# A change to a kernel

A Trainium2 kernel in raw Bass for eight cores. Each change is traced through the code before it is run; then its result is given, and at the end why.

## The inputs

From the reference program:

~~~python
D_MODEL = 4096
BATCH = 4
SEQ = 4096
DEPTH = 1
MEM_LEN = 256
MIX_WIDTH = D_MODEL
GROUP_DIM = 128
CONV_WIDTH = MIX_WIDTH // 2
SCONV_WIDTH = MIX_WIDTH - CONV_WIDTH
N_CONV_GROUPS = CONV_WIDTH // GROUP_DIM
N_SCONV_HEADS = SCONV_WIDTH // GROUP_DIM
IN_WIDTH = 2 * CONV_WIDTH + 3 * SCONV_WIDTH
CONV_KERNEL = 31
SHORT_KERNEL = 3
FFN_KERNEL = 3
D_FF = ((8 * D_MODEL // 3 + 255) // 256) * 256
N_XATTN_HEADS = 4
XATTN_HEAD_DIM = D_MODEL // N_XATTN_HEADS
EPS = 1e-6
kernel_name = "hybrid_conformer_shortconv_xattn_convffn"
def setup_inputs(seed: int = 0) -> dict:
    key = jax.random.key(seed)
    ks = jax.random.split(key, 24)
    def nrm(k, shape, scale):
        return jax.random.normal(k, shape, jnp.float32) * scale
    def gain(k, shape):
        return 1.0 + 0.02 * jax.random.normal(k, shape, jnp.float32)
    L = DEPTH
    return {
        "x": nrm(ks[0], (BATCH, SEQ, D_MODEL), 1.0),
        "mem": nrm(ks[1], (BATCH, MEM_LEN, D_MODEL), 1.0),
        "g_mix": gain(ks[2], (L, D_MODEL)),
        "w_in": nrm(ks[3], (L, D_MODEL, IN_WIDTH), D_MODEL ** -0.5),
        "conv_a_w": nrm(ks[4], (L, CONV_KERNEL, CONV_WIDTH), CONV_KERNEL ** -0.5),
        "conv_a_b": nrm(ks[5], (L, CONV_WIDTH), 0.02),
        "ln_a_g": gain(ks[6], (L, CONV_WIDTH)),
        "ln_a_b": nrm(ks[7], (L, CONV_WIDTH), 0.02),
        "conv_b_w": nrm(ks[8], (L, SHORT_KERNEL, SCONV_WIDTH), SHORT_KERNEL ** -0.5),
        "w_out": nrm(ks[9], (L, MIX_WIDTH, D_MODEL), MIX_WIDTH ** -0.5),
        "g_xattn": gain(ks[10], (L, D_MODEL)),
        "g_mem": gain(ks[11], (D_MODEL,)),
        "w_q": nrm(ks[12], (L, D_MODEL, D_MODEL), D_MODEL ** -0.5),
        "w_k": nrm(ks[13], (L, D_MODEL, D_MODEL), D_MODEL ** -0.5),
        "w_v": nrm(ks[14], (L, D_MODEL, D_MODEL), D_MODEL ** -0.5),
        "w_o": nrm(ks[15], (L, D_MODEL, D_MODEL), D_MODEL ** -0.5),
        "g_ffn": gain(ks[16], (L, D_MODEL)),
        "w_gate": nrm(ks[17], (L, D_MODEL, D_FF), D_MODEL ** -0.5),
        "w_up": nrm(ks[18], (L, D_MODEL, D_FF), D_MODEL ** -0.5),
        "conv_f_w": nrm(ks[19], (L, FFN_KERNEL, D_FF), FFN_KERNEL ** -0.5),
        "w_down": nrm(ks[20], (L, D_FF, D_MODEL), D_FF ** -0.5),
        "g_final": gain(ks[21], (D_MODEL,)),
    }
~~~

## The kernel

This version passes the check below. Parts that the changes do not touch are left out, as marked.

~~~python
import numpy as np
from collections import deque
from contextlib import ExitStack
import concourse.bass as bass
import concourse.mybir as mybir
from concourse.bass_utils import run_bass_kernel_spmd
F32 = mybir.dt.float32
BF16 = mybir.dt.bfloat16
ALU = mybir.AluOpType
AF = mybir.ActivationFunctionType
AX = mybir.AxisListType
D = 4096
SEQ = 4096
TOK_CORE = 2048
HALO = 32
HT = 1024
MEM = 256
INW = 10240
DFF = 11008
FC = 86
EPS = 1e-6
NW = 6
AW = 1058
NSLOT = 130
DP = [(0, 16), (16, 16), (32, 12), (44, 16), (60, 16), (76, 10)]
P_GMIX, P_GX, P_GF, P_GFIN, P_GMEM = 0, 32, 64, 96, 128
# ... lines 27 to 30 left out
P_CBW = P_LNB + 16
P_CFW = P_CBW + 48
P_MASK = P_CFW + FC * 3
P_EPS = P_MASK + 1
NPAR = P_EPS + 1
class T:
    __slots__ = ("name", "w", "r", "dsem", "dcount")
    def __init__(self, name):
        self.name = name
        self.w = None
        self.r = {}
        self.dsem = None
        self.dcount = 0
# ... lines 44 to 49 left out
class Prog:
# ... lines 51 to 72 left out
    def op(self, en, fn, reads=(), writes=()):
# ... lines 74 to 76 left out
        ev = (en, eng.count)
        eng.ops.append(("op", fn, waits, None))
# ... lines 79 to 85 left out
    def dma(self, en, out, in_, semT, reads=(), writes=()):
        eng = self.engs[en]
        waits = self._deps(eng, reads, writes)
        if semT.dsem is None:
            semT.dsem = "d%d" % len(self.dsems)
            self.dsems.append(semT.dsem)
        semT.dcount += 1
        ev = (semT.dsem, 16 * semT.dcount)
        def fn(e):
            i = e.dma_start(out=out, in_=in_)
            return i, i
        eng.ops.append(("dma", fn, waits, semT.dsem))
# ... lines 98 to 104 left out
    def wait_all(self, en, tiles):
        eng = self.engs[en]
        waits = self._deps(eng, [], tiles)
        eng.ops.append(("wait", None, waits, None))
    def emit(self, nc, es):
        sems = {}
        for n in list(self.engs) + self.dsems:
# ... lines 112 to 115 left out
        def make(en):
            eng = self.engs[en]
            def body(e):
                for kind, fn, waits, sig in eng.ops:
# ... lines 120 to 123 left out
                    if kind == "dma" or len(waits) == 0:
# ... lines 125 to 127 left out
                    else:
# ... lines 129 to 131 left out
                        first._wait_ge(sems[waits[0][0]], waits[0][1])
# ... lines 133 to 140 left out
class BG:
# ... lines 142 to 145 left out
    def run(self, budget):
        while self.q and budget > 0:
            cost, fn = self.q.popleft()
            fn()
            budget -= cost
    def drain(self):
        self.run(1e9)
def build():
    nc = bass.Bass("TRN2", target_bir_lowering=False)
# ... lines 155 to 161 stand in the diff
    w_out = din("w_out", [32, 128, 4096])
    w_qt = din("w_q", [4, 16, 128, 2048])
    w_k = din("w_k", [32, 128, 4096])
    w_v = din("w_v", [32, 128, 4096])
    w_o = din("w_o", [4, 16, 128, 2048])
    w_gate = din("w_gate", [FC, 128, 4096])
    w_up = din("w_up", [FC, 128, 4096])
    w_down = din("w_down", [32, 128, FC * 128])
# ... lines 170 to 176 stand in the diff
    vt_scr = scrd("vt_scr", [4, 128, 8 * MEM], BF16)
    g_scr = scrd("g_scr", [2, 128, 64 * MEM], BF16)
    vw_scr = scrd("vw_scr", [16, 128, 8 * 256], BF16)
    pg = Prog()
    es = ExitStack()
    es.enter_context(nc.allow_low_precision("bf16 matmul operands with fp32 PSUM accumulation"))
# ... lines 183 to 197 stand in the diff
    cbhist = sb("cbhist", [128, 16, 2], F32)
    ghist = sb("ghist", [128, FC, 2], F32)
    misc = sb("misc", [128, 2 * HT + 4], BF16)
    arena = sb("arena", [128, 4, AW], F32)
    yc = sb("yc", [128, HT + 2], F32)
    a3f = sb("a3f", [128, 2304], BF16)
    sm = sb("sm", [128, 36], F32)
    ps = es.enter_context(nc.psum_tensor("ps", [128, 8, 512], F32))
    RT = [[T("R%d_%d" % (i, c)) for c in range(32)] for i in range(2)]
    RgT = [[T("Rg%d_%d" % (i, c)) for c in range(8)] for i in range(2)]
    wT = [T("w%d" % i) for i in range(NW)]
    parT, constT = T("par"), T("const")
    stT = [T("st0"), T("st1")]
    hstT = [T("hst0"), T("hst1")]
    uhT = [T("uh%d" % j) for j in range(16)]
    cbhT = [T("cbh%d" % j) for j in range(16)]
    ghT = [T("gh%d" % j) for j in range(FC)]
    kvoT = [T("kvo0"), T("kvo1")]
    arT = [T("ar%d" % i) for i in range(4)]
    ycT = T("yc")
    sqT, mixoT = T("sq"), T("mixo")
    smT = T("sm")
    bkT = [T("bk%d" % i) for i in range(8)]
    hD = [[T("hD%d_%d" % (i, c)) for c in range(32)] for i in range(2)]
    mixD = [[T("mixD%d_%d" % (i, c)) for c in range(32)] for i in range(2)]
    fD = [[T("fD%d_%d" % (i, c)) for c in range(FC)] for i in range(2)]
    ktD = [T("ktD%d" % i) for i in range(4)]
    vtD = [T("vtD%d" % i) for i in range(4)]
    gD = [T("gD%d" % i) for i in range(4)]
    vwD = [T("vwD%d" % i) for i in range(16)]
    u_, y_, cb_, sg_ = [arena[:, i, :] for i in range(4)]
    uT, yT, cbT, sgT = arT
    kvo = [misc[:, 0:512], misc[:, 512:1024]]
    sq_ = a3f[:, 0:1056]
    mixo = a3f[:, 1152:2208]
    psf = ps[:, :, :].rearrange("p a b -> p (a b)")
    IN = [(3, 352, 0), (2, 512, 0)]
    ST = [(3, 342, 30), (2, 512, 0)]
# ... lines 236 to 241 stand in the diff
            return [3 * i, 3 * i + 1, 3 * i + 2]
        i = nxt("acc1", 3)
        return [2 * i, 2 * i + 1]
    def av(bk, nb, n):
        return ps[:, bk[0]:bk[0] + nb, 0:n]
    def bT(bk):
        return [bkT[b] for b in bk]
    def v(ap, nb):
        return ap.rearrange("p (b n) -> p b n", b=nb)
    def pc(col):
        return par[:, col:col + 1]
    cnt = {"w": 0, "acc0": 0, "acc1": 0, "kv": 0, "ring": 0, "aux": 0, "tb": 0}
    def nxt(key, n):
        i = cnt.get(key, 0) % n
        cnt[key] = i + 1
        return i
    def act(out, in_, func, reads, writes, **kw):
        def fn(e):
            i = e.activation(out=out, in_=in_, func=func, **kw)
            return i, i
        pg.op("act", fn, reads=reads, writes=writes)
    def tt(out, in0, in1, op, reads, writes):
        def fn(e):
            i = e.tensor_tensor(out=out, in0=in0, in1=in1, op=op)
            return i, i
        pg.op("dve", fn, reads=reads, writes=writes)
    def stt(out, in0, scalar, in1, op0, op1, reads, writes):
        def fn(e):
            i = e.scalar_tensor_tensor(out=out, in0=in0, scalar=scalar, in1=in1, op0=op0, op1=op1)
            return i, i
        pg.op("dve", fn, reads=reads, writes=writes)
    def ts(out, in0, s1, s2, op0, op1, reads, writes):
        def fn(e):
            if s2 is None:
                i = e.tensor_scalar(out=out, in0=in0, scalar1=s1, scalar2=None, op0=op0)
            else:
                i = e.tensor_scalar(out=out, in0=in0, scalar1=s1, scalar2=s2, op0=op0, op1=op1)
            return i, i
        pg.op("dve", fn, reads=reads, writes=writes)
    def recip(out, in_, reads, writes):
        def fn(e):
            i = e.reciprocal(out=out, in_=in_)
            return i, i
        pg.op("dve", fn, reads=reads, writes=writes)
    def mms(lst, reads, writes):
        def fn(e):
            first = last = None
            for (out, lhsT, rhs, s, t) in lst:
                last = e.matmul(out, lhsT=lhsT, rhs=rhs, start=s, stop=t)
                if first is None:
                    first = last
            return first, last
        pg.op("pe", fn, reads=reads, writes=writes)
    def trs(lst, reads, writes):
        def fn(e):
            first = last = None
            for (out, in_, idn) in lst:
                last = e.transpose(out, in_, idn)
                if first is None:
                    first = last
            return first, last
        pg.op("pe", fn, reads=reads, writes=writes)
    def wload(src, n):
# ... lines 305 to 313 stand in the diff
            lst = []
# ... lines 315 to 321 stand in the diff
        return bk
    ring_lists = {}
    busy = set()
    def ring(name):
        lst = ring_lists[name]
        for _ in lst:
            rec = lst[nxt("ring_" + name, len(lst))]
            if rec[2].name not in busy:
                busy.add(rec[2].name)
                return rec
        raise RuntimeError("no free buffer")
    def free(rec):
        busy.discard(rec[2].name)
    e_hst = [(hst[i][:, :], [hstT[i]], hstT[i]) for i in range(2)]
    e_ar = [(arena[:, i, 0:HT + 2], [arT[i]], arT[i]) for i in range(4)]
    e_yc = (yc[:, :], [ycT], ycT)
# ... lines 338 to 357 stand in the diff
        xs = [R[1][:, c, 0:2 * n].bitcast(F32) for c in range(32)]
        for b in range(3):
            for g in range(8):
                pg.dma("sp", R[1][:, 4 * g:4 * g + 4, 0:2 * n].bitcast(F32),
                       xin[4 * g:4 * g + 4, :, b * n:(b + 1) * n].rearrange("c p t -> p c t"),
                       RgT[1][g], writes=RT[1][4 * g:4 * g + 4])
            sqs = [(sq_[:, 0:n], sqT), (mixo[:, 0:n], mixoT)]
# ... lines 365 to 393 stand in the diff
    def kv_unit(wd, dstD, dscr, e_):
        bk, bkt = aux_bank()
# ... lines 396 to 402 stand in the diff
        act(kvo[kb][:, 0:MEM], dst, AF.Copy, bkt, [kvoT[kb]])
        pg.dma("act", dscr[e_ // 8][:, (e_ % 8) * MEM:(e_ % 8 + 1) * MEM], kvo[kb][:, 0:MEM], kvoT[kb],
               reads=(kvoT[kb],), writes=(dstD[e_ // 8],))
    def aux_bank():
        i = 6 + nxt("aux", 2)
        return i, [bkT[i]]
    KT = hst[0][:, 0:HT].bitcast(BF16)
    VT = hst[1][:, 0:HT].bitcast(BF16)
    def g_unit(h, dp):
        if dp == 0:
            pg.dma("sp", KT, kt_scr[h], hstT[0], reads=(ktD[h],), writes=(hstT[0],))
        bk, bkt = aux_bank()
        si = wload(w_qt[h, dp], 2048)
        mms([(ps[:, bk, dd * 256:(dd + 1) * 256], wsl[si][:, (dd * 8 + ec) * 128:(dd * 8 + ec + 1) * 128],
# ... lines 417 to 423 stand in the diff
        if db == 0:
            pg.dma("sp", VT, vt_scr[h], hstT[1], reads=(vtD[h],), writes=(hstT[1],))
        bk, bkt = aux_bank()
        si = wload(w_o[h, db], 2048)
        mms([(ps[:, bk, mc * 256:(mc + 1) * 256], VT[:, ec * MEM + mc * 128:ec * MEM + mc * 128 + 128],
              wsl[si][:, ec * 256:(ec + 1) * 256], ec == 0, ec == 7) for mc in range(2) for ec in range(8)],
            [wT[si], hstT[1]], bkt)
# ... lines 431 to 440 stand in the diff
        bufs = {}
        def load(c):
            rec = ring("in")
            pg.dma("sp", rec[0][:, 0:HT], xin[c][:, HALO + HT:HALO + 2 * HT], rec[2], writes=rec[1])
            bufs[c] = rec
# ... lines 446 to 462 left out
    def norm_items(bg, H, gcol, r, srcs, rname, lead=1):
        bufs = {}
        n, base = NST[H], ST[H][2]
        def load(c):
            rec = ring(rname)
            src, dT = srcs(c)
            pg.dma("sp", rec[0][:, 0:n], src, rec[2], reads=dT, writes=rec[1])
            bufs[c] = rec
        def item(c):
# ... lines 472 to 476 left out
            rec = bufs.pop(c)
            free(rec)
            buf, bT_, _ = rec
            stt(R[r][:, c, base:base + n], buf[:, 0:n], pc(gcol + c), st[H][:, :], ALU.mult, ALU.mult,
# ... lines 481 to 488 stand in the diff
            m = min(4, nk - 4 * g)
            def fn(g=g, m=m):
                pg.dma("sp", R[r][:, 4 * g:4 * g + m, rbase:rbase + n],
                       scr[k0 + 4 * g:k0 + 4 * g + m, :, c0:c0 + n].rearrange("c p t -> p c t"),
                       RgT[r][g], reads=dT[H][k0 + 4 * g:k0 + 4 * g + m], writes=RT[r][4 * g:4 * g + m])
            out.append(fn)
        return out
    fT = [T("f%d" % i) for i in range(NSLOT)]
    fsem = [T("fsem%d" % i) for i in range(24)]
    def inherit(dst, srcs):
        for t in srcs:
            evs = list(t.r.items()) + ([t.w] if t.w is not None else [])
            for sk, val in evs:
                if dst.r.get(sk, 0) < val:
                    dst.r[sk] = val
    def f_loads(b, k0, k1):
        out = []
        k = k0
        while k < k1:
            s0 = (86 * b + k) % NSLOT
            m = min(8, k1 - k, NSLOT - s0)
            def fn(k=k, s0=s0, m=m):
                pg.dma("sp", RR[:, s0 * 512:(s0 + m) * 512], f_scr[b][:, k * 512:(k + m) * 512],
                       fsem[nxt("fsem", 24)], reads=fD[b // 2][k:k + m], writes=fT[s0:s0 + m])
# ... lines 513 to 516 left out
        nb, n, _ = ST[H]
        o = 0 if H == 0 else 2
        bk = acc(H)
# ... lines 520 to 523 left out
        nb, n, _ = ST[H]
# ... lines 525 to 529 left out
        nb, n, _ = ST[H]
        w = nb * n
        bk = acc(H)
        pv = av(bk, nb, n)
        mms([(ps[:, bk[b], 0:n], onesB[:, :], sq_[:, b * n:(b + 1) * n], True, True)
             for b in range(nb)], [sqT, constT], bT(bk))
        act(pv, pv, AF.Ln, [parT], bT(bk), bias=pc(P_EPS))
        act(pv, pv, AF.Exp, [], bT(bk), scale=-0.5)
# ... lines 538 to 552 left out
    def mix_stage(H, slot_hook):
        cq = BG()
        geo = IN[H]
        nb, n, _ = geo
# ... lines 557 to 560 left out
        for j in range(17):
# ... lines 562 to 594 left out
            cq.drain()
# ... lines 596 to 605 left out
            if j >= 1:
                ln_a2(j - 1, H, bl)
            if full:
# ... lines 609 to 763 stand in the diff
    dnbT = []
    for nm, buf, par_t in (("h0", hst[0][:, 0:HT], hstT[0]), ("h1", hst[1][:, 0:HT], hstT[1]),
                           ("mi", misc[:, 0:2 * HT].bitcast(F32), kvoT[0])):
# ... lines 767 to 775 left out
    for i in range(10):
        t = T("kq%d" % i)
        src = yc[:, (i - 8) * 512:(i - 7) * 512] if i >= 8 else arena[:, i // 2, (i % 2) * 512:(i % 2 + 1) * 512]
        keepb.append((src, [t], t))
# ... lines 780 to 786 stand in the diff
        def load(oc):
            rec = ring("dn")
            pg.dma("sp", rec[0], h_scr[oc][:, hb:hb + 512], rec[2], reads=(hD[b // 2][oc],), writes=rec[1])
            bufs[oc] = rec
        def mm(oc, pcs):
# ... lines 792 to 794 left out
            for (k0, m) in pcs:
# ... lines 796 to 803 left out
                mms(lst, [wT[si]] + rd, [bkT[bk]])
        def fini(oc):
            bk = banks[oc]
# ... lines 807 to 813 stand in the diff
        for fn in f_loads(b, 66 if b == 0 else 44, FC):
            fn()
        for oc in range(NF):
            mm(oc, DP[:cut])
        nl = f_loads(b + 1, 0, 44) if b < 3 else []
        for oc in range(32):
            mm(oc, DP[cut:] if oc < NF else DP)
            fini(oc)
            if nl and oc >= NF and oc % 3 == 0:
                nl.pop(0)()
# ... lines 824 to 830 stand in the diff
            return
        for c in range(32):
            buf, bT_, _ = keepb[c]
            stt(buf, buf, pc(P_GFIN + c), stv, ALU.mult, ALU.mult, [svT, parT], bT_)
# ... lines 835 to 841 stand in the diff
            free(rc)
            o = rc[0]
            stt(o, o, pc(P_GFIN + cc), st[b % 2][:, 0:512], ALU.mult, ALU.mult, [stT[b % 2], parT], rc[1])
            pg.dma("sp", out_d[cc][:, b * 512:(b + 1) * 512], o, rc[2], reads=rc[1], writes=(outT[cc],))
        def item(c):
            rec = ring("dn")
# ... lines 848 to 856 left out
    bg0, bgs, bgn = BG(), BG(), BG()
# ... lines 858 to 861 left out
    def hook0(s):
        if s < 8:
            bg0.run(7.0)
        elif s < 50:
            bg0.drain()
# ... lines 867 to 871 left out
        else:
            while kvs:
                kv_unit(*kvs.pop(0))
            bgs.drain()
            bgn.run(3.0 if s % 5 == 4 else 1.3)
    mix_stage(0, hook0)
    bgn.drain()
# ... lines 879 to 884 stand in the diff
            if gvw:
                f, h, i = gvw.pop(0)
                f(h, i)
        if s >= 40 and s % 4 == 0 and ld:
            ld.pop(0)()
    mix_stage(1, hook1)
    while gvw:
        f, h, i = gvw.pop(0)
# ... lines 893 to 934 stand in the diff
        inherit(keepb[22 + i][2], [ycT if i >= 8 else arT[i // 2]])
    bgf = BG()
    for b in range(4):
        dn_stage(b, bgf)
    pg.wait_all("sp", hstT + [ycT] + kvoT + arT + RT[0] + outT + hD[1] + hD[0] + [t for t, _ in dnbT])
# ... lines 940 to 968 left out
def make_in_maps(inp, ncores=8):
    x = np.asarray(inp["x"], np.float32)
    mem = np.asarray(inp["mem"], np.float32)
# ... lines 972 to 980 left out
    pars = [pack_params(small, 0), pack_params(small, 1)]
    maps = []
    for c in range(ncores):
        b, half = c // 2, c % 2
        t0 = half * TOK_CORE
        xi = np.zeros((D, HALO + TOK_CORE), np.float32)
        if half == 0:
            xi[:, HALO:] = x[b, 0:TOK_CORE].T
# ... lines 989 to 995 stand in the diff
def kernel(**inputs):
    key = "full"
# ... lines 998 to 1004 left out
        b, half = c // 2, c % 2
        out[b, half * TOK_CORE:(half + 1) * TOK_CORE] = res.results[c]["out"].reshape(D, TOK_CORE).T
    return out
~~~

## The check

Each version is built for the chip and then run in the instruction-level simulator with its race detector on. The run must end, and the outputs must be finite and agree with the reference within bounds. A version can fail by a data race, a semaphore race, a deadlock, NaN or inf, wrong values, a read of memory that it has not written, or a refusal by the build. The simulator fills memory that was never written with NaN and refuses most reads of bytes that still belong to an earlier tile.

## Change 1, to the kernel above

~~~diff
--- before.py
+++ after.py
@@ -155,7 +155,7 @@
     def din(name, shp):
         return nc.dram_tensor(name, shp, F32, kind="ExternalInput").ap()
     xin = din("xin", [32, 128, HALO + TOK_CORE])
-    memin = din("memin", [32, 128, MEM])
+    memin = din("memin", [16, 128, 2 * MEM])
     par_d = din("params", [128, NPAR])
     id_d = din("ident", [128, 128])
     w_in = din("w_in", [80, 128, 4096])
@@ -170,7 +170,8 @@
     out_d = nc.dram_tensor("out", [32, 128, TOK_CORE], F32, kind="ExternalOutput").ap()
     def scrd(name, shp, dt):
         return nc.dram_tensor(name, shp, dt, kind="Internal").ap()
-    h_scr = scrd("h_scr", [32, 128, 2 + TOK_CORE], F32)
+    h_scr = scrd("h_scr", [32, 128, 64 + TOK_CORE], F32)
+    hx_scr = scrd("hx_scr", [32, 128, HT], BF16)
     mix_scr = scrd("mix_scr", [32, 128, 2 + TOK_CORE], BF16)
     f_scr = scrd("f_scr", [4, 128, FC * 512], BF16)
     kt_scr = scrd("kt_scr", [4, 128, 8 * MEM], BF16)
@@ -183,15 +184,14 @@
     def sb(name, shape, dt):
         return es.enter_context(nc.sbuf_tensor(name, shape, dt))
     NR0 = 32 * (HALO + HT)
-    RR = sb("RR", [128, NSLOT * 512], BF16)
-    R = [RR[:, 0:NR0].rearrange("p (c t) -> p c t", c=32), RR[:, NR0:NSLOT * 512].rearrange("p (c t) -> p c t", c=32)]
+    NR1 = 32 * (HT + 2)
+    RR = sb("RR", [128, NR0 + NR1], BF16)
+    R = [RR[:, 0:NR0].rearrange("p (c t) -> p c t", c=32), RR[:, NR0:NR0 + NR1].rearrange("p (c t) -> p c t", c=32)]
     wsl = [sb("wsl%d" % i, [128, 2048], BF16) for i in range(NW)]
     par = sb("par", [128, NPAR], F32)
     identB = sb("identB", [128, 128], BF16)
     onesB = sb("onesB", [128, 128], BF16)
-    onesBr = sb("onesBr", [128, 128], BF16)
     onesF = sb("onesF", [128, 128], F32)
-    onesR = sb("onesR", [128, 128], F32)
     st = [sb("st0", [128, HT + 2], F32), sb("st1", [128, HT], F32)]
     hst = [sb("hst%d" % i, [128, HT + 2], F32) for i in range(2)]
     uhist = sb("uhist", [128, 16, 30], F32)
@@ -236,6 +236,7 @@
     MN = [(2, 512, 32), (2, 512, 0)]
     NST = [HT + 2, HT]
     HB = [0, HT + 2]
+    HP = [62, HT + 64]
     def acc(H):
         if H == 0:
             i = nxt("acc0", 2)
@@ -305,9 +306,9 @@
         si = nxt("w", NW)
         pg.dma("pool", wsl[si][:, 0:n], src, wT[si], reads=(), writes=(wT[si],))
         return si
-    def chunk(wd, oc, H, r, geo, k0, nk, blocks=None):
+    def chunk(wd, oc, H, r, geo, k0, nk, bk=None):
         nb, n, base = geo
-        bk = acc(H)
+        bk = acc(H) if bk is None else bk
         n0 = (nk + 1) // 2
         for (a, m) in ((0, n0), (n0, nk - n0)):
             si = wload(wd[oc][:, (k0 + a) * 128:(k0 + a + m) * 128], m * 128)
@@ -315,7 +316,7 @@
             for kk in range(m):
                 k = a + kk
                 lw = wsl[si][:, kk * 128:(kk + 1) * 128]
-                for b in (range(nb) if blocks is None else blocks):
+                for b in range(nb):
                     c0 = base + b * n
                     lst.append((ps[:, bk[b], 0:n], lw, R[r][:, k, c0:c0 + n], k == 0, k == nk - 1))
             mms(lst, [wT[si]] + RT[r][a:a + m], bT(bk))
@@ -338,20 +339,19 @@
     e_mi = (misc[:, :].bitcast(F32), kvoT, kvoT[0])
     ring_lists["in"] = e_hst
     ring_lists["att"] = e_hst + [e_yc, e_mi]
+    ring_lists["x1"] = e_hst
     ring_lists["big"] = e_hst + [e_yc, e_mi] + e_ar
     pg.dma("sp", par[:, :], par_d, parT, writes=(parT,))
     pg.dma("sp", yc[:, 0:128], id_d, ycT, writes=(ycT,))
     act(identB[:, :], yc[:, 0:128], AF.Copy, [ycT], [constT])
     def f_init(e):
         e.memset(onesB[:, :], 1.0 / 128.0)
-        e.memset(onesBr[:, :], 1.0 / 4096.0)
-        e.memset(onesF[:, :], 1.0 / 128.0)
         e.memset(cb_[:, 0:2], 0.0)
-        i = e.memset(onesR[:, :], 1.0 / 4096.0)
+        i = e.memset(onesF[:, :], 1.0 / 128.0)
         return i, i
     pg.op("dve", f_init, writes=[constT, cbT])
     def rstd_from(psap, psT, dst, dT):
-        act(dst, psap, AF.Sqrt, psT + [parT], [dT], bias=pc(P_EPS))
+        act(dst, psap, AF.Sqrt, psT + [parT], [dT], bias=pc(P_EPS), scale=1.0 / 32.0)
         recip(dst, dst, [], [dT])
     def start_x():
         n = 352
@@ -365,29 +365,31 @@
             for c in range(32):
                 sb_, sT = sqs[c % 2]
                 act(sb_, xs[c], AF.Square, [RT[1][c]], [sT])
-                mms([(ps[:, 7, 0:n], onesBr[:, :], sb_, c == 0, c == 31)], [sT, constT], [bkT[7]])
+                mms([(ps[:, 7, 0:n], onesB[:, :], sb_, c == 0, c == 31)], [sT, constT], [bkT[7]])
             rd = yc[:, 0:n]
             rstd_from(ps[:, 7, 0:n], [bkT[7]], rd, ycT)
             for c in range(32):
                 stt(R[0][:, c, b * n:(b + 1) * n], xs[c], pc(P_GMIX + c), rd, ALU.mult, ALU.mult,
                     [RT[1][c], ycT, parT], [RT[0][c]])
-    memf = R[1][:, 0:16, :].bitcast(F32).rearrange("p a b -> p (a b)")
-    memn = R[1][:, 16:24, :].rearrange("p a b -> p (a b)")
+    def memf(c):
+        return R[1][:, c // 2, (c % 2) * 512:(c % 2 + 1) * 512].bitcast(F32)
+    def memn(c):
+        return R[1][:, 16 + c // 4, (c % 4) * MEM:(c % 4 + 1) * MEM]
     def mem_items(bg):
         def load():
             for g in range(4):
-                pg.dma("sp", memf[:, g * 2048:(g + 1) * 2048].rearrange("p (c t) -> p c t", t=MEM),
-                       memin[8 * g:8 * g + 8].rearrange("c p t -> p c t"), RgT[1][g],
+                pg.dma("sp", R[1][:, 4 * g:4 * g + 4, 0:1024].bitcast(F32),
+                       memin[4 * g:4 * g + 4].rearrange("c p t -> p c t"), RgT[1][g],
                        writes=RT[1][4 * g:4 * g + 4])
         bg.add(0.1, load)
         def sqs(c):
-            act(sq_[:, 0:MEM], memf[:, c * MEM:(c + 1) * MEM], AF.Square, [RT[1][c // 2]], [sqT])
-            mms([(ps[:, 7, 0:MEM], onesBr[:, :], sq_[:, 0:MEM], c == 0, c == 31)], [sqT, constT], [bkT[7]])
+            act(sq_[:, 0:MEM], memf(c), AF.Square, [RT[1][c // 2]], [sqT])
+            mms([(ps[:, 7, 0:MEM], onesB[:, :], sq_[:, 0:MEM], c == 0, c == 31)], [sqT, constT], [bkT[7]])
         for c in range(32):
             bg.add(0.6, lambda c=c: sqs(c))
         bg.add(2.0, lambda: rstd_from(ps[:, 7, 0:MEM], [bkT[7]], st[1][:, 0:MEM], stT[1]))
         def nm(c):
-            stt(memn[:, c * MEM:(c + 1) * MEM], memf[:, c * MEM:(c + 1) * MEM], pc(P_GMEM + c), st[1][:, 0:MEM],
+            stt(memn(c), memf(c), pc(P_GMEM + c), st[1][:, 0:MEM],
                 ALU.mult, ALU.mult, [RT[1][c // 2], stT[1], parT], [RT[1][16 + c // 4]])
         for c in range(32):
             bg.add(0.45, lambda c=c: nm(c))
@@ -396,7 +398,7 @@
         dst = ps[:, bk, 0:256]
         for kh in range(2):
             si = wload(wd[e_][:, kh * 2048:(kh + 1) * 2048], 2048)
-            mms([(dst, wsl[si][:, kk * 128:(kk + 1) * 128], memn[:, (kh * 16 + kk) * MEM:(kh * 16 + kk + 1) * MEM],
+            mms([(dst, wsl[si][:, kk * 128:(kk + 1) * 128], memn(kh * 16 + kk),
                   kh == 0 and kk == 0, kh == 1 and kk == 15) for kk in range(16)],
                 [wT[si]] + RT[1][16 + kh * 4:20 + kh * 4], bkt)
         kb = nxt("kv", 2)
@@ -417,7 +419,9 @@
               KT[:, ec * MEM:(ec + 1) * MEM], ec == 0, ec == 7) for dd in range(2) for ec in range(8)],
             [wT[si], hstT[0]], bkt)
         kb = nxt("kv", 2)
-        act(kvo[kb], ps[:, bk, :], AF.Copy, bkt, [kvoT[kb]])
+        for dd in range(2):
+            act(kvo[kb][:, dd * 256:(dd + 1) * 256], ps[:, bk, dd * 256:(dd + 1) * 256], AF.Identity, bkt + [parT],
+                [kvoT[kb]], scale=pc(P_GX + 2 * dp + dd))
         pg.dma("act", g_scr[h // 2].rearrange("p (k h m) -> p k h m", h=2, m=MEM)[:, 2 * dp:2 * dp + 2, h % 2, :],
                kvo[kb].rearrange("p (k m) -> p k m", m=MEM), kvoT[kb], reads=(kvoT[kb],), writes=(gD[h],))
     def vw_unit(h, db):
@@ -431,10 +435,10 @@
         kb = nxt("kv", 2)
         act(kvo[kb], ps[:, bk, :], AF.Copy, bkt, [kvoT[kb]])
         pg.dma("act", vw_scr[db][:, h * 512:(h + 1) * 512], kvo[kb], kvoT[kb], reads=(kvoT[kb],), writes=(vwD[db],))
-    def stat_finish(H):
+    def stat_finish(H, bk=None):
         nb, n, _ = ST[H]
-        bk = acc(H)
-        mms([(ps[:, bk[b], 0:n], onesR[:, :], st[H][:, b * n:(b + 1) * n], True, True) for b in range(nb)],
+        bk = acc(H) if bk is None else bk
+        mms([(ps[:, bk[b], 0:n], onesF[:, :], st[H][:, b * n:(b + 1) * n], True, True) for b in range(nb)],
             [stT[H], constT], bT(bk))
         rstd_from(av(bk, nb, n), bT(bk), v(st[H][:, :], nb), stT[H])
     def xstat_items(bg):
@@ -481,8 +485,6 @@
                 bT_ + [stT[H], parT], [RT[r][c]])
         for c in range(32):
             bg.add(1.25, lambda c=c: item(c))
-    def hsrc(H):
-        return lambda c: (h_scr[c][:, HB[H]:HB[H] + NST[H]], [hD[H][c]])
     def load_R(r, scr, dT, H, nk, rbase, c0, n, k0=0):
         out = []
         for g in range((nk + 3) // 4):
@@ -609,155 +611,231 @@
                 conv_items(cq, j, H)
                 slot_hook(5 * j + 4)
         ln_b(15, H)
-    def res_chunk(H, oc, pv, bks, nb, rec, base, stats, first, stv, keep=None, svT=None):
+    def res_chunk(H, oc, pv, bks, nb, rec, base, first, stv, keep=None, svT=None, bf=None):
         svT = stT[H] if svT is None else svT
         buf, bT_, sT = rec
         free(rec)
         w = pv.shape[1] * pv.shape[2]
         o, oT = (buf[:, 0:w], bT_) if keep is None else keep
         tt(v(o, nb), v(buf[:, 0:w], nb), pv, ALU.add, bT_ + bks, oT)
-        if stats:
-            if first:
-                act(stv, o, AF.Square, oT, [svT])
+        if bf is not None:
+            dst, dT, sc = bf
+            if sc is None:
+                act(dst, o, AF.Copy, oT, dT)
             else:
-                act(pv, v(o, nb), AF.Square, oT, bks)
+                act(dst, o, AF.Identity, oT + [parT], dT, scale=sc)
+        if first:
+            act(stv, o, AF.Square, oT, [svT])
+        else:
+            act(pv, v(o, nb), AF.Square, oT, bks)
         if keep is None:
             pg.dma("act", h_scr[oc][:, base:base + w], o, sT, reads=oT, writes=(hD[H][oc],))
-        if stats and not first:
+        if not first:
             tt(v(stv, nb), v(stv, nb), pv, ALU.add, bks, [svT])
-    def out_stage(H, bg, budget, hook=None):
-        bufs = {}
-        geo = ST[H]
-        nb, n, _ = geo
-        def load(oc):
-            rec = ring("big")
+    def xload(H, rname):
+        rec = ring(rname)
+        def go(oc):
             c0 = 30 + HB[H]
             pg.dma("sp", rec[0][:, 0:NST[H]], xin[oc][:, c0:c0 + NST[H]], rec[2], writes=rec[1])
-            bufs[oc] = rec
-        load(0)
-        load(1)
+            return rec
+        return go
+    def hload(H, oc, rec):
+        pg.dma("sp", rec[0][:, 0:NST[H]], h_scr[oc][:, HP[H]:HP[H] + NST[H]], rec[2], reads=(hD[H][oc],),
+               writes=rec[1])
+        return rec
+    def out_stage0():
+        nb, n, _ = ST[0]
+        bufs = {}
+        for q in range(2):
+            bufs[q] = xload(0, "big")(q)
         for oc in range(32):
-            bk = chunk(w_out, oc, H, H, geo, 0, 32)
+            bk = chunk(w_out, oc, 0, 0, ST[0], 0, 32)
             if oc + 2 < 32:
-                load(oc + 2)
-            res_chunk(H, oc, av(bk, nb, n), bT(bk), nb, bufs.pop(oc), HB[H], True, oc == 0, st[H][:, :])
-            bg.run(budget)
-            if hook is not None:
-                hook(oc)
-        stat_finish(H)
+                bufs[oc + 2] = xload(0, "big")(oc + 2)
+            res_chunk(0, oc, av(bk, nb, n), bT(bk), nb, bufs.pop(oc), HP[0], oc == 0, st[0][:, :],
+                      bf=(R[1][:, oc, 0:HT + 2], [RT[1][oc]], None))
+    XB = [5, 6]
+    def out1_units():
+        bufs = {}
+        def unit(oc):
+            if oc == 0:
+                bufs[0] = xload(1, "x1")(0)
+            if oc + 1 < 32:
+                bufs[oc + 1] = xload(1, "x1")(oc + 1)
+            bk = chunk(w_out, oc, 1, 1, ST[1], 0, 32, bk=XB)
+            res_chunk(1, oc, av(bk, 2, 512), bT(bk), 2, bufs.pop(oc), HP[1], oc == 0, st[1][:, :],
+                      bf=(sq_[:, 0:HT], [sqT], None))
+            pg.dma("act", hx_scr[oc], sq_[:, 0:HT], sqT, reads=(sqT,), writes=(hxD[oc],))
+        return [lambda oc=oc: unit(oc) for oc in range(32)]
     P_ = a3f
-    aT2 = [sqT, mixoT]
+    TW = (114, 128)
+    PT_T = ([sqT, mixoT], [sqT])
+    def stat_col(H):
+        tw = TW[H]
+        nt = (9, 8)[H]
+        bk, bkt = aux_bank() if H == 0 else (7, [bkT[7]])
+        mms([(ps[0:tw, bk, 2 * i:2 * i + 2], st[H][:, i * tw:(i + 1) * tw], onesF[:, 0:2], True, True)
+             for i in range(nt)], [stT[H], constT], bkt)
+        rc = sm[0:tw, 24:24 + nt]
+        act(rc, ps[0:tw, bk, 0:2 * nt].rearrange("p (t u) -> p t u", u=2)[:, :, 0], AF.Sqrt, bkt + [parT], [smT],
+            bias=par[0:tw, P_EPS:P_EPS + 1], scale=1.0 / 32.0)
+        recip(rc, rc, [], [smT])
+        ts(rc, rc, 1.0 / 32.0, None, ALU.mult, None, [], [smT])
     def t_unit(H, p, tg):
-        tw = (114, 128)[H]
+        tw = TW[H]
         t0, tn = tg
         w = tn * tw
+        lst, ev = [], []
         for hh in range(2):
             h = 2 * p + hh
             prow = arena[:, h, :].bitcast(BF16)[:, 0:2 * NST[H]].rearrange("p (m t) -> p m t", m=2)
-            b, bt = aux_bank()
-            pb = ps[:, b, :].bitcast(BF16)
-            trs([(pb[:, mc * w + q * tw:mc * w + (q + 1) * tw],
-                  P_[0:tw, (q * 2 + hh) * 256 + mc * 128:(q * 2 + hh) * 256 + mc * 128 + 128], identB[0:tw, 0:tw])
-                 for mc in range(2) for q in range(tn)], aT2 + [constT], bt)
-            act(prow[:, :, t0 * tw:t0 * tw + w], pb[:, 0:2 * w].rearrange("p (m t) -> p m t", m=2), AF.Copy,
-                bt, [arT[h]])
-    def s_stage(H, bg, budget):
-        tw = (114, 128)[H]
-        groups = ((0, 3), (3, 3), (6, 3)) if H == 0 else ((0, 3), (3, 3), (6, 2))
-        base = ST[H][2]
+            b = 6 + hh if H == 0 else 7
+            pb = ps[:, b, :].bitcast(BF16)[:, 0:2 * w] if H == 0 else ps[:, b, :].bitcast(BF16)[:, hh * 512:hh * 512 + 2 * w]
+            lst += [(pb[:, mc * w + q * tw:mc * w + (q + 1) * tw],
+                     P_[0:tw, (q * 2 + hh) * 256 + mc * 128:(q * 2 + hh) * 256 + mc * 128 + 128], identB[0:tw, 0:tw])
+                    for mc in range(2) for q in range(tn)]
+            ev.append((prow[:, :, t0 * tw:t0 * tw + w], pb.rearrange("p (m t) -> p m t", m=2), bkT[b], arT[h]))
+        trs(lst, PT_T[H] + [constT], list(dict.fromkeys(e[2] for e in ev)))
+        for (dst, src, b_, a_) in ev:
+            act(dst, src, AF.Copy, [b_], [a_])
+    def s_unit(H, p, tg, b0, mid=None):
+        tw = TW[H]
+        t0, tn = tg
+        sbk = bkT[b0:b0 + tn]
+        for q in range(8):
+            si = nxt("w", NW)
+            pg.dma("pool", wsl[si][:, :], g_scr[p][:, q * 2048:(q + 1) * 2048], wT[si],
+                   reads=(gD[2 * p], gD[2 * p + 1]), writes=(wT[si],))
+            lst = []
+            for kk in range(4):
+                k = q * 4 + kk
+                for tc in range(tn):
+                    c0 = (t0 + tc) * tw
+                    lst.append((ps[0:tw, b0 + tc, :], R[1][:, k, c0:c0 + tw],
+                                wsl[si][:, kk * 512:(kk + 1) * 512], k == 0, k == 31))
+            mms(lst, [wT[si]] + RT[1][q * 4:q * 4 + 4], sbk)
+            if q == 5 and mid is not None:
+                mid()
+        S3 = ps[0:tw, b0:b0 + tn, :].rearrange("p t (h m) -> p (t h) m", h=2)
+        nt = 2 * tn
+        P3 = P_[0:tw, 0:nt * 256].rearrange("p (t m) -> p t m", m=256)
+        pT = PT_T[H]
+        def fm(e):
+            i = e.reduce_max(out=sm[0:tw, 0:nt], in_=S3, axis=AX.X)
+            return i, i
+        pg.op("dve", fm, reads=sbk, writes=[smT])
+        stt(sm[0:tw, 6:6 + nt].rearrange("p (t h) -> p t h", h=2), sm[0:tw, 0:nt].rearrange("p (t h) -> p t h", h=2),
+            -1.0, sm[0:tw, 24 + t0:24 + t0 + tn].unsqueeze(2).to_broadcast([tw, tn, 2]), ALU.mult, ALU.mult, [], [smT])
+        for i in range(nt):
+            c = 24 + t0 + i // 2
+            act(P3[:, i, :], S3[:, i, :], AF.Exp, sbk + [smT], pT + [smT], bias=sm[0:tw, 6 + i:7 + i],
+                scale=sm[0:tw, c:c + 1], accum_out=sm[0:tw, 12 + i:13 + i])
+        recip(sm[0:tw, 18:18 + nt], sm[0:tw, 12:12 + nt], [], [smT])
+        tt(P3, P3, sm[0:tw, 18:18 + nt].unsqueeze(2).to_broadcast([tw, nt, 256]), ALU.mult, [smT], pT)
+    NPF = 12
+    def pf_rec(i):
+        o = (8 + 2 * i) * 1056
+        return (RR[:, o:o + 2052].bitcast(F32), RT[0][8 + 2 * i:10 + 2 * i], pfT[i])
+    pfT = [T("pf%d" % i) for i in range(NPF)]
+    def s_stage0():
+        stat_col(0)
+        bufs = {i: pf_rec(i) for i in range(NPF)}
         pend = None
-        for ui, (p, tg) in enumerate([(p, tg) for p in range(2) for tg in groups]):
-            t0, tn = tg
-            b0 = 3 * (ui % 2)
-            sbk = bkT[b0:b0 + tn]
-            for q in range(8):
-                si = nxt("w", NW)
-                pg.dma("pool", wsl[si][:, :], g_scr[p][:, q * 2048:(q + 1) * 2048], wT[si],
-                       reads=(gD[2 * p], gD[2 * p + 1]), writes=(wT[si],))
-                lst = []
-                for kk in range(4):
-                    k = q * 4 + kk
-                    for tc in range(tn):
-                        c0 = base + (t0 + tc) * tw
-                        lst.append((ps[0:tw, b0 + tc, :], R[H][:, k, c0:c0 + tw],
-                                    wsl[si][:, kk * 512:(kk + 1) * 512], k == 0, k == 31))
-                mms(lst, [wT[si]] + RT[H][q * 4:q * 4 + 4], sbk)
-                if q == 4 and pend is not None:
-                    t_unit(H, *pend)
-                    pend = None
-                bg.run(budget / 8)
-            S3 = ps[0:tw, b0:b0 + tn, :].rearrange("p t (h m) -> p (t h) m", h=2)
-            nt = 2 * tn
-            P3 = P_[0:tw, 0:nt * 256].rearrange("p (t m) -> p t m", m=256)
-            def fm(e, S3=S3, nt=nt):
-                i = e.reduce_max(out=sm[0:tw, 0:nt], in_=S3, axis=AX.X)
-                return i, i
-            pg.op("dve", fm, reads=sbk, writes=[smT])
-            ts(sm[0:tw, 9:9 + nt], sm[0:tw, 0:nt], -1.0 / 32.0, None, ALU.mult, None, [], [smT])
-            for tc in range(nt):
-                act(P3[:, tc, :], S3[:, tc, :], AF.Exp, sbk + [smT], aT2 + [smT], bias=sm[0:tw, 9 + tc:10 + tc],
-                    scale=1.0 / 32.0, accum_out=sm[0:tw, 18 + tc:19 + tc])
-            recip(sm[0:tw, 27:27 + nt], sm[0:tw, 18:18 + nt], [], [smT])
-            tt(P3, P3, sm[0:tw, 27:27 + nt].unsqueeze(2).to_broadcast([tw, nt, 256]), ALU.mult, [smT], aT2)
+        for ui, (p, tg) in enumerate([(p, tg) for p in range(2) for tg in ((0, 3), (3, 3), (6, 3))]):
+            s_unit(0, p, tg, 3 * (ui % 2), mid=None if pend is None else (lambda a=pend: t_unit(0, *a)))
+            for i in (2 * ui, 2 * ui + 1):
+                hload(0, i, bufs[i])
             pend = (p, tg)
-        return pend
-    def pv_stage(H):
+        t_unit(0, *pend)
+        return bufs
+    vwslot = [0]
+    def pv_mm(H, oc, bk):
+        nb, n, _ = ST[H]
+        if oc % 2 == 0:
+            vwslot[0] = nxt("w", NW) if H == 0 else NW
+            si = vwslot[0]
+            pg.dma("pool" if H == 0 else "sp", vsl[si][:, :], vw_scr[oc // 2], vslT[si], reads=(vwD[oc // 2],),
+                   writes=(vslT[si],))
+        si = vwslot[0]
+        lst = []
+        for i in range(8):
+            lw = vsl[si][:, i * 256 + (oc % 2) * 128:i * 256 + (oc % 2) * 128 + 128]
+            prow = arena[:, i // 2, :].bitcast(BF16)
+            for b in range(nb):
+                c0 = (i % 2) * NST[H] + b * n
+                lst.append((ps[:, bk[b], 0:n], lw, prow[:, c0:c0 + n], i == 0, i == 7))
+        mms(lst, [vslT[si]] + arT, bT(bk))
+    vsl = wsl + [P_[:, 0:2048]]
+    vslT = wT + [sqT]
+    def pv_stage0(bufs, hook):
+        nb, n, _ = ST[0]
+        for oc in range(32):
+            if 12 <= oc + 3 < 32:
+                bufs[oc + 3] = hload(0, oc + 3, ring("att"))
+            bk = acc(0)
+            pv_mm(0, oc, bk)
+            res_chunk(0, oc, av(bk, nb, n), bT(bk), nb, bufs.pop(oc), HP[0], oc == 0, st[0][:, :],
+                      bf=(R[0][:, oc, 30:HT + 32], [RT[0][oc]], pc(P_GF + oc)))
+            hook(oc)
+        stat_finish(0)
+    def att1_units():
+        out = []
+        st_ = {"pend": None}
+        for p in range(2):
+            for t0 in range(0, 8, 2):
+                def su(p=p, t0=t0):
+                    if st_["pend"] is None:
+                        stat_col(1)
+                    else:
+                        t_unit(1, *st_["pend"])
+                    s_unit(1, p, (t0, 2), 5)
+                    st_["pend"] = (p, (t0, 2))
+                out.append(su)
+        out.append(lambda: t_unit(1, *st_["pend"]))
         bufs = {}
-        nb, n, _ = ST[H]
-        def load(oc):
-            rec = ring("att")
-            pg.dma("sp", rec[0][:, 0:NST[H]], h_scr[oc][:, HB[H]:HB[H] + NST[H]], rec[2], reads=(hD[H][oc],),
-                   writes=rec[1])
-            bufs[oc] = rec
-        load(0)
-        load(1)
-        si = None
+        def pvu(oc):
+            if oc == 0:
+                bufs[0] = hload(1, 0, ring("x1"))
+            if oc + 1 < 32:
+                bufs[oc + 1] = hload(1, oc + 1, ring("x1"))
+            pv_mm(1, oc, XB)
+            res_chunk(1, oc, av(XB, 2, 512), bT(XB), 2, bufs.pop(oc), HP[1], oc == 0, st[1][:, :],
+                      bf=(R[1][:, oc, 0:HT], [RT[1][oc]], pc(P_GF + oc)))
         for oc in range(32):
-            if oc % 2 == 0:
-                si = nxt("w", NW)
-                pg.dma("pool", wsl[si][:, :], vw_scr[oc // 2], wT[si], reads=(vwD[oc // 2],), writes=(wT[si],))
-            bk = acc(H)
-            lst = []
-            for i in range(8):
-                lw = wsl[si][:, i * 256 + (oc % 2) * 128:i * 256 + (oc % 2) * 128 + 128]
-                prow = arena[:, i // 2, :].bitcast(BF16)
-                for b in range(nb):
-                    c0 = (i % 2) * NST[H] + b * n
-                    lst.append((ps[:, bk[b], 0:n], lw, prow[:, c0:c0 + n], i == 0, i == 7))
-            mms(lst, [wT[si]] + arT, bT(bk))
-            if oc + 2 < 32:
-                load(oc + 2)
-            res_chunk(H, oc, av(bk, nb, n), bT(bk), nb, bufs.pop(oc), HB[H], True, oc == 0, st[H][:, :])
-        stat_finish(H)
-    GB = [(cb_, cbT), (u_, uT)]
-    GC = [(yc[:, 0:HT], ycT), (y_[:, 0:HT], yT)]
+            out.append(lambda oc=oc: pvu(oc))
+        out.append(lambda: stat_finish(1, XB))
+        return out
+    GB = [(cb_, [cbT]), (u_, [uT])]
+    GC = [(yc[:, 0:HT], [ycT]), (y_[:, 0:HT], [yT])]
     MO = [(sq_[:, 0:HT], sqT), (mixo[:, 0:HT], mixoT)]
-    def gu_stage(H, bg, budget, hook):
+    mif = misc[:, :].bitcast(F32)
+    def gu_stage(H, hook):
         for fc in range(FC):
-            gb, gbT = GB[fc % 2]
-            gc, gcT = GC[fc % 2]
-            mo, moT = MO[fc % 2]
-            geo = ST[H]
-            nb, n, _ = geo
-            bk = chunk(w_gate, fc, H, H, geo, 0, 32)
             if H == 0:
-                act(v(gb[:, 0:HT + 2], nb), av(bk, nb, n), AF.Copy, bT(bk), [gbT])
-                act(gb[:, 0:2], gb[:, 0:2], AF.Identity, [parT], [gbT], scale=pc(P_MASK))
-                act(ghist[:, fc, :], gb[:, HT:HT + 2], AF.Copy, [gbT], [ghT[fc]])
+                gb, gbT, gc, gcT, mo, moT = yc, [ycT], mif[:, 0:HT], kvoT, mixo[:, 0:HT], mixoT
+                bg_, bu_ = [0, 1, 2], [3, 4]
             else:
-                act(gb[:, 0:2], ghist[:, fc, :], AF.Copy, [ghT[fc]], [gbT])
-                act(v(gb[:, 2:2 + HT], nb), av(bk, nb, n), AF.Copy, bT(bk), [gbT])
+                (gb, gbT), (gc, gcT), (mo, moT) = GB[fc % 2], GC[fc % 2], MO[fc % 2]
+                bg_ = bu_ = None
+            nb, n, _ = ST[H]
+            bk = chunk(w_gate, fc, H, H, ST[H], 0, 32, bk=bg_)
+            if H == 0:
+                tt(v(gb[:, 0:HT + 2], nb), v(st[0][:, :], nb), av(bk, nb, n), ALU.mult, [stT[0]] + bT(bk), gbT)
+                act(gb[:, 0:2], gb[:, 0:2], AF.Identity, [parT], gbT, scale=pc(P_MASK))
+                act(ghist[:, fc, :], gb[:, HT:HT + 2], AF.Copy, gbT, [ghT[fc]])
+            else:
+                act(gb[:, 0:2], ghist[:, fc, :], AF.Copy, [ghT[fc]], gbT)
+                tt(v(gb[:, 2:2 + HT], nb), v(st[1][:, :], nb), av(bk, nb, n), ALU.mult, [stT[1]] + bT(bk), gbT)
             col = P_CFW + fc * 3
-            ts(gc, gb[:, 0:HT], pc(col), None, ALU.mult, None, [gbT, parT], [gcT])
+            ts(gc, gb[:, 0:HT], pc(col), None, ALU.mult, None, gbT + [parT], gcT)
             for k in (1, 2):
-                stt(gc, gb[:, k:k + HT], pc(col + k), gc, ALU.mult, ALU.add, [gbT, parT], [gcT])
-            act(gc, gc, AF.Silu, [], [gcT])
-            bg.run(budget)
-            bk = chunk(w_up, fc, H, H, MN[H], 0, 32)
-            tt(v(mo, 2), v(gc, 2), av(bk, 2, 512), ALU.mult, [gcT] + bT(bk), [moT])
+                stt(gc, gb[:, k:k + HT], pc(col + k), gc, ALU.mult, ALU.add, gbT + [parT], gcT)
+            act(gc, gc, AF.Silu, [], gcT)
+            tt(gc, gc, st[H][:, (2 - 2 * H):(2 - 2 * H) + HT], ALU.mult, [stT[H]], gcT)
+            bk = chunk(w_up, fc, H, H, MN[H], 0, 32, bk=bu_)
+            tt(v(mo, 2), v(gc, 2), av(bk, 2, 512), ALU.mult, gcT + bT(bk), [moT])
             pg.dma("sp", f_scr[2 * H:2 * H + 2, :, fc * 512:(fc + 1) * 512].rearrange("b p t -> p b t"), v(mo, 2), moT,
                    reads=(moT,), writes=(fD[H][fc],))
-            bg.run(budget)
             hook(fc)
     outT = [T("o%d" % c) for c in range(32)]
     dnb = []
@@ -780,7 +858,7 @@
     def dn_stage(b, bg):
         last = b == 3
         NF, cut = 5, (4 if b == 0 else 3)
-        hb = 2 + b * 512
+        hb = 64 + b * 512
         stv, svT = st[b % 2][:, 0:512], stT[b % 2]
         bufs = {}
         banks = {}
@@ -807,7 +885,7 @@
             if oc + 3 < 32:
                 load(oc + 3)
             keep = (keepb[oc][0], keepb[oc][1]) if last else None
-            res_chunk(b // 2, oc, ps[:, bk:bk + 1, :], [bkT[bk]], 1, bufs.pop(oc), hb, True, oc == 0, stv,
+            res_chunk(b // 2, oc, ps[:, bk:bk + 1, :], [bkT[bk]], 1, bufs.pop(oc), hb, oc == 0, stv,
                       keep=keep, svT=svT)
         for q in range(3):
             load(q)
@@ -824,7 +902,7 @@
             bg.run(1.3)
         bg.drain()
         bk = nxt("dnb", 8)
-        mms([(ps[:, bk, :], onesR[:, :], stv, True, True)], [svT, constT], [bkT[bk]])
+        mms([(ps[:, bk, :], onesF[:, :], stv, True, True)], [svT, constT], [bkT[bk]])
         rstd_from(ps[:, bk, :], [bkT[bk]], stv, svT)
         if not last:
             fin_items(bg, b)
@@ -835,7 +913,7 @@
             pg.dma("sp" if c % 2 else "act", out_d[c][:, b * 512:(b + 1) * 512], buf, keepb[c][2],
                    reads=bT_, writes=(outT[c],))
     def fin_items(bg, b):
-        hb = 2 + b * 512
+        hb = 64 + b * 512
         bufs = []
         def fin():
             cc, rc = bufs.pop(0)
@@ -879,6 +957,7 @@
     gvw = []
     for h in range(4):
         gvw += [(g_unit, h, i) for i in range(16)] + [(vw_unit, h, i) for i in range(16)]
+    hxD = [T("hx%d" % c) for c in range(32)]
     ld = load_R(0, mix_scr, mixD, 0, 32, 30, 0, HT + 2)
     def hook1(s):
         for _ in range(2 if s % 3 < 2 else 1):
@@ -893,42 +972,35 @@
         f(h, i)
     while ld:
         ld.pop(0)()
+    out_stage0()
+    pre = s_stage0()
     ld = load_R(1, mix_scr, mixD, 1, 32, 0, HT + 2, HT)
-    def hook2(oc):
-        if oc >= 2 and oc % 2 == 0 and ld:
+    def hook_pv(oc):
+        if oc >= 16 and oc % 2 == 0 and ld:
             ld.pop(0)()
-    nobg = BG()
-    out_stage(0, nobg, 0, hook2)
-    bgn = BG()
-    norm_items(bgn, 0, P_GX, 0, hsrc(0), "big", lead=2)
-    out_stage(1, bgn, 1.5)
-    bgn.drain()
-    bgn = BG()
-    norm_items(bgn, 1, P_GX, 1, hsrc(1), "att")
-    pend = s_stage(0, bgn, 6.0)
-    bgn.drain()
-    t_unit(0, *pend)
-    pv_stage(0)
-    bgn = BG()
-    norm_items(bgn, 0, P_GF, 0, hsrc(0), "att")
-    pend = s_stage(1, bgn, 6.0)
-    bgn.drain()
-    t_unit(1, *pend)
-    pv_stage(1)
-    bgn = BG()
-    ring_lists["gu"] = e_hst
-    norm_items(bgn, 1, P_GF, 1, hsrc(1), "gu", lead=1)
-    gu_stage(0, bgn, 1.3, lambda fc: None)
-    bgn.drain()
+    pv_stage0(pre, hook_pv)
+    o1, a1 = out1_units(), att1_units()
+    ldx = load_R(1, hx_scr, [None, hxD], 1, 32, 0, 0, HT)
+    def hook_gu(fc):
+        if fc >= 2 and o1:
+            o1.pop(0)()
+            if not o1:
+                for fn in ldx:
+                    fn()
+        elif fc >= 37 and a1:
+            a1.pop(0)()
+    gu_stage(0, hook_gu)
+    assert not o1 and not a1
     for sl in range(66):
         inherit(fT[sl], RT[0][sl * 512 // 1056:(sl * 512 + 511) // 1056 + 1])
     ld = f_loads(0, 0, 66)
     def hookg(fc):
         if fc >= 20 and fc % 4 == 0 and ld:
             ld.pop(0)()
-    gu_stage(1, nobg, 0, hookg)
+    gu_stage(1, hookg)
     for sl in range(66, NSLOT):
-        inherit(fT[sl], [RT[1][(sl - 66) // 2]])
+        q0 = (sl - 66) * 512
+        inherit(fT[sl], RT[1][q0 // 1026:(q0 + 511) // 1026 + 1])
     for t, p in dnbT:
         inherit(t, [p] + (kvoT if p is kvoT[0] else []))
     for i in range(10):
@@ -989,7 +1061,7 @@
         else:
             xi[:] = x[b, t0 - HALO:t0 + TOK_CORE].T
         m = {"xin": xi.reshape(32, 128, HALO + TOK_CORE),
-             "memin": np.ascontiguousarray(mem[b].T).reshape(32, 128, MEM), "params": pars[half]}
+             "memin": np.ascontiguousarray(mem[b].T.reshape(16, 2, 128, MEM).transpose(0, 2, 1, 3)).reshape(16, 128, 2 * MEM), "params": pars[half]}
         m.update(wts)
         maps.append(m)
     return maps
~~~

### Trace

1. Hunks in order.
 - `memin` becomes [16,128,512]. `h_scr` widens to 64+2048 columns and `hx_scr` is new.
 - `RR` is sized NR0+NR1 and `R[1]` rows become 1026 wide. `onesBr` and `onesR` go.
 - `HP=[62,1088]` is added. `chunk` takes `bk` and loses `blocks`. Ring "x1" is added.
 - The mean constants become 1/128, with `scale=1/32` in `rstd_from`.
 - `memf` and `memn` become functions.
 - `g_unit` folds in the P_GX gain. `stat_finish` takes `bk`.
 - `res_chunk` gains `bf`. New: `out_stage0`, `out1_units`, `stat_col`, `s_unit`, `s_stage0`, `pv_mm`, `pv_stage0`, `att1_units`; `t_unit` is rewritten. `gu_stage` multiplies by the rstd itself.
 - `dn_stage` and `fin_items` use offset 64. The driver runs the half-1 units inside `gu_stage(0)`. `inherit` uses 1026. The host packs `memin`.

2. Space. `RR` was 130*512*2 = 133120 B. It is now (33792+32832)*2 = 133248 B, so 128 B more. Removed are `onesBr` (256 B) and `onesR` (512 B), for a net fall of 640 B. The f slots need 66560 elements out of 66624. NR0 = 66*512, so slot 66 starts at `R[1]`. Slot 129 has q0 = 32256, and (32256+511)//1026 = 31, so every slot inherits valid tiles. Row pitch 2052 B is a multiple of 4, so the F32 bitcasts stay aligned.

3. Memory input. The load puts pair c//2 into 1024 bf16 columns, which is 512 fp32. `memf(c)` takes half c%2, matching the host transpose. `memn(31)` is row 23, columns 768:1024, tracked by `RT[1][23]`. Consistent.

4. Normalisation constants. 1/128 times `scale=1.0/32.0` is 1/4096, and eps is added after the scale. `onesF` remains 1/128 for its older users. `stat_col(0)` makes nine [114,2] outputs in one bank. Each is a complete single-matmul group, so cleared written-bits harm nothing. It fills `sm[24:33]`, while `s_unit` uses 0:24. The column holds rstd/32, used as the Exp scale with bias -max*scale. P_GX sits on the row partitions of G, chunk 2dp+dd. The algebra agrees.

5. `h_scr` offsets. Half 0 writes 62:1088 and half 1 writes 1088:2112, which is the full width. `dn_stage` block 0 reads 64:576, skipping the two halo tokens. Correct.

6. `out_stage0` writes raw h in bf16 to `R[1]` under `RT[1][oc]`. The last readers there, mix_stage(1) and the kv units, are traced earlier under the same tiles. `s_unit(0)` reads columns up to 9*114 = 1026, all written.

7. Do the prefetches in `pf_rec` collide with `bf` writes to `R[0]`? Record i covers rows 8+2i and 9+2i. At oc=8 the write hits row 8, used by record 0. That record was consumed at oc=0, and its store reads `RT[0][8:10]`, so the write waits. At oc=11 record 11 is rows 30 and 31 while the write goes to row 11. Every row r≥8 belongs to record (r-8)//2 < r. Closed by the `RT[0][8 + 2 * i:10 + 2 * i]` list.

8. PSUM in `gu_stage(0)`: gate uses banks 0-2, up uses 3-4, `XB` and `s_unit(1)` use 5-6, and `stat_col(1)`/`t_unit(1)` use 7. `t_unit(1)` has w=256, so hh=1 occupies bf16 columns 512:1024 of bank 7, exactly the bank. Each access names its `bkT`. No conflict.

9. Hook counts. `o1` has 32 units, run at fc=2..33. `a1` has 8+1+32+1 = 42 units, run at fc=37..78. FC is 86, so the assert holds. `ldx` is issued at fc=33, after the last `w_out` chunk has read `R[1]`. `RT[1]` and `hxD` order it.

10. Which parts of `a3f` are live in this interleave? `gu_stage(0)` uses `mixo[:, 0:HT]` with `mixoT`, and `mixo = a3f[:, 1152:2208]`, so it is columns 1152:2176. `s_unit(1)` has nt=4, so `P3` is columns 0:1024, inside `sq_` and under `sqT`. That is separate. The `out1_units` copy uses `sq_[:, 0:HT]`, columns 0:1024, also separate.

11. `pv_mm(1)`: `vwslot[0] = ... NW`, so si=6, `vsl[6] = P_[:, 0:2048]`, `vslT[6] = sqT`. The load
 `pg.dma(... "sp", vsl[si][:, :], vw_scr[oc // 2], vslT[si], ..., writes=(vslT[si],))`
 writes columns 0:2048 but names only `sqT`. Columns 1152:2048 are also `mixo` columns 0:896, under `mixoT`. Does anything else order the two? Unit oc=0 is a1 index 9, at fc=46. In that trip:
 - DVE `tt(v(mo, 2), ..., [moT])` writes columns 1152:2176.
 - sp starts the `f_scr` store reading them, semaphore of `mixoT`.
 - `hook(46)` starts the h loads on sp, then the `vw_scr[0]` load into columns 0:2048.
 The last waits only for users of `sqT` (transposes reading P) and for `vwD[0]`. Nothing waits for the store's semaphore. Both DMAs are on sp, but the Trainium skill (DMA: Bandwidth & Descriptors) says two DMAs through the same engine are not ordered, and the ordering available is the completion semaphore. So a DMA read and a DMA write of columns 1152:2048 are unordered.

12. The next trip adds more. At fc=47 the DVE product rewrites columns 1152:2176 after waiting for the fc=46 store and the up matmul. The hook then runs `pv_mm(1, 1, XB)`, which takes no new load because oc is odd. It reads `vsl[6]`, where i=5..7 use columns from 1408 upwards. Its list names `sqT`, never `mixoT`, so the PE reads race that DVE write. In the usual timing the matmul also takes gate products as VW weights. Middle trip oc=16 (fc=62) and last even trip oc=30 (fc=76) repeat the pattern: 16 overlapping loads in all.

13. Could H=0 show the same? There `pv_mm` uses `nxt("w", NW)`, slots 0..5, never slot 6. `gu_stage(1)` alternates sq and mixo, but `a1` is empty by then. The fault is confined to the half-1 PV units.

14. Remaining places. In `gu_stage(0)` the gate path uses `yc` and `misc`, leaving `arena` to prow and `hst` to ring "x1", each under its own tile. The rstd slice for H=0 is 2:1026 of `st[0]`, for H=1 0:1024 of `st[1]`. `stat_finish(1, XB)` at fc=78 precedes gu_stage(1). New operands are fp32 or bf16 in legal places, and every PSUM write from ACT/DVE is fp32.

15. Weighing. No build or space fault was found, and no unwritten read. The certain fault is the `vsl[6]` alias: missing order between the `f_scr` store and the `vw_scr` load at fc=46, then between DVE writes and PE reads at fc=47. Wrong values would also follow, but the unordered access is met first, with the race detector on. The forecast is a data race in SBUF on `a3f` columns 1152:2048.

Verdict before the run: it fails with a data race (chance of passing: 3 in 100).

### Result

The version failed with a data race.

~~~text
RaceCondition: Single-core race (core 0)
WRITE(a3f) without proper synchronization with prior op READ(a3f) which is PE instruction #32024, but this WRITE is only synchronized with PE instructions through #32014.
Prior Instruction I-32740 :  PE Matmult out=[dt.float32@ps_set+3072:[[4096, 128], [1, 512]]] in=[dt.bfloat16@arena_set+4744:[[8464, 128], [1, 512]], dt.bfloat16@a3f_set+1152:[[2304, 128], [1, 128]]] start_tensor_calc=False stop_tensor_calc=False tile_size=(128, 128) tile_position=(0, 0) 
Current Instruction I-67631 : DVE TensorTensor wait:S[s_dve]>=1983 out=[dt.bfloat16@a3f_set+1152:[[2304, 128], [1, 1024]]] in=[dt.float32@misc_set:[[1026, 128], [1, 1024]], dt.float32@ps_set+1536:[[4096, 128], [1, 1024]]] op=AluOpType.mult  update:S[s_dve]++1
~~~

## Trying a fix

Step 12 found it: DVE's `mixo` product (I-67631, `a3f` from 1152) waits only through PE #32014, missing `pv_mm` read #32024 (i=4, odd oc). Naming `mixoT` would still lose the weights before odd oc. Separate storage is needed; `wsl` rotates four slots per trip, fewer than six.

~~~diff
--- before.py
+++ after.py
@@ -753,7 +753,7 @@
         nb, n, _ = ST[H]
         if oc % 2 == 0:
-            vwslot[0] = nxt("w", NW) if H == 0 else NW
+            vwslot[0] = nxt("w", NW)
             si = vwslot[0]
-            pg.dma("pool" if H == 0 else "sp", vsl[si][:, :], vw_scr[oc // 2], vslT[si], reads=(vwD[oc // 2],),
+            pg.dma("pool", vsl[si][:, :], vw_scr[oc // 2], vslT[si], reads=(vwD[oc // 2],),
                    writes=(vslT[si],))
         si = vwslot[0]
@@ -766,6 +766,6 @@
                 lst.append((ps[:, bk[b], 0:n], lw, prow[:, c0:c0 + n], i == 0, i == 7))
         mms(lst, [vslT[si]] + arT, bT(bk))
-    vsl = wsl + [P_[:, 0:2048]]
-    vslT = wT + [sqT]
+    vsl = wsl
+    vslT = wT
     def pv_stage0(bufs, hook):
         nb, n, _ = ST[0]
~~~

The VW weights no longer touch `a3f`. A slot s taken at even oc is followed by four gate and up loads, s+1 to s+4, before odd oc reads s; the sixth load comes back to s and waits through `wT[s]`. No SBUF is added. The new risk is a ring count broken by another load between the two units, and none is printed there. A second fault hidden by the first, in the interleaved half-1 units, remains possible. Chance of passing: 87 in 100.

The patched version passed the check.

The run confirms that half-1 VW weights held in the `wsl` ring pass the check, where `P_[:, 0:2048]` under `sqT` did not; the patched version was not run on a chip. It cures the fault. Given up are the separate half-1 slot and the sp queue for its loads. The four edits were run only together; no other place to mend shows in the printed lines.

## Why change 1 failed

The rule is that an access to a byte range must list every dependency name over it under which a conflicting access stands, unless something else orders the two, and that data needed over two trips must not share bytes rewritten in between. It comes from `_deps`, which is given only the tiles a call lists, and from the engines running apart. Before the change, `pv_stage` kept VW weights in `wsl` under `wT` and ended before `gu_stage(0)` wrote `mixo`.

A chip is exposed to the same fault: the Trainium skill's architecture page says engines run in parallel and unsynced access to the same memory is a real hazard. Here gate products can replace VW weights.

The trace in hindsight. Steps 11 and 12 decided it, and step 12 names the reported pair of engines. Step 12 is incomplete in "i=5..7 use columns from 1408 upwards": that holds for odd oc, but i=4 reads 1152:1280 as well, the very range reported. Its "usual timing" was a guess; the reported matmul read before the write. Step 15's claim that the unordered access is met before wrong values is borne out. It lists the sp DMA pair at fc=46 before the engine pair, but the message reports DVE against PE. The reported PE read waits behind the `vw_scr` load, which had been issued with no report of the DMA pair. Step 11 is too broad in calling that pair unordered because both DMAs are on sp: within one ring, a later packet's write does come after an earlier packet's read, so the pair is open only where the two DMAs put the same bytes on different engines. Step 5 is false in "which is the full width": the two halves write columns 62:2112 of `h_scr`, and columns 0:62 are neither written nor read, which is harmless.

To carry over. When a change makes a new view over a buffer that already has several dependency names, compare its column range with every named piece and list each one it overlaps at every load and read that nothing else orders. Check also whether an engine later in program order can run ahead of the earlier write, and whether the data must outlive a rewrite of the shared bytes; if so, names alone do not help and it needs storage of its own.
